# A change to a kernel

A Trainium2 kernel in raw Bass. Each change is traced through the code before it is run; then its result is given, and at the end why.

## The inputs

From the reference program:

~~~python
D_MODEL = 2048
BATCH = 1
SEQ = 256
DEPTH = 2
GRID_W = 64
CTX_LEN = 256
N_MIXERS = 2
N_ATTN = (DEPTH + N_MIXERS - 1) // N_MIXERS
N_CONV = DEPTH // N_MIXERS
DIFF_HEADS = 8
HEAD_DIM = 128
V_HEAD_DIM = 2 * HEAD_DIM
QK_WIDTH = DIFF_HEADS * 2 * HEAD_DIM
V_WIDTH = DIFF_HEADS * V_HEAD_DIM
QKV_WIDTH = 2 * QK_WIDTH + V_WIDTH
ROPE_THETA = 10000.0
Q_BLOCK = 128
CONV_W = 3
D_FF = 5632
N_MOD = 6
EPS = 1e-6
kernel_name = "hybrid_diffattn_shortconv_dit_trunk"
_drawn_inputs = setup_inputs
def setup_inputs(seed: int = 0) -> dict:
    key = jax.random.key(seed)
    ks = jax.random.split(key, 24)
    f32 = jnp.float32
    nrm = lambda k, shape, s: jax.random.normal(k, shape, f32) * s
    d = D_MODEL
    return {
        "x": nrm(ks[0], (BATCH, SEQ, d), 1.0),
        "c": nrm(ks[1], (BATCH, d), 1.0),
        "ctx": nrm(ks[2], (BATCH, CTX_LEN, d), 1.0),
        "c_ctx": nrm(ks[3], (d,), 1.0),
        "w_ada": nrm(ks[4], (DEPTH, d, N_MOD * d), 0.5 * d ** -0.5),
        "b_ada": nrm(ks[5], (DEPTH, N_MOD * d), 0.02),
        "attn_w_qkv": nrm(ks[6], (N_ATTN, d, QKV_WIDTH), d ** -0.5),
        "attn_w_o": nrm(ks[7], (N_ATTN, V_WIDTH, d), V_WIDTH ** -0.5),
        "attn_lambda_q1": nrm(ks[8], (N_ATTN, HEAD_DIM), 0.1),
        "attn_lambda_k1": nrm(ks[9], (N_ATTN, HEAD_DIM), 0.1),
        "attn_lambda_q2": nrm(ks[10], (N_ATTN, HEAD_DIM), 0.1),
        "attn_lambda_k2": nrm(ks[11], (N_ATTN, HEAD_DIM), 0.1),
        "attn_subln_gain": 1.0 + nrm(ks[12], (N_ATTN, V_HEAD_DIM), 0.02),
        "sconv_w_in": nrm(ks[13], (N_CONV, d, 3 * d), d ** -0.5),
        "sconv_conv": nrm(ks[14], (N_CONV, CONV_W, d), CONV_W ** -0.5),
        "sconv_w_out": nrm(ks[15], (N_CONV, d, d), d ** -0.5),
        "ffn_w_up": nrm(ks[16], (DEPTH, d, 2 * D_FF), d ** -0.5),
        "ffn_conv": nrm(ks[17], (DEPTH, CONV_W, 2 * D_FF), CONV_W ** -0.5),
        "ffn_w_down": nrm(ks[18], (DEPTH, D_FF, d), D_FF ** -0.5),
        "final_gain": 1.0 + nrm(ks[19], (d,), 0.02),
    }
def setup_inputs(seed=0):
    import zlib
    import numpy as np
    out = dict(_drawn_inputs(seed))
    spreads = {}
    factors = {'attn_lambda_q1': 5.025,
     'attn_lambda_k1': 6.644,
     'attn_lambda_q2': 5.146,
     'attn_lambda_k2': 4.212,
     'attn_subln_gain': 8.0,
     'final_gain': 2.919}
    for name, (base, spread) in spreads.items():
        noise = np.random.default_rng([zlib.crc32(name.encode()), seed]).standard_normal(out[name].shape)
        drawn = base * np.exp(spread * noise) if base else spread * noise
        out[name] = __import__('jax').numpy.asarray(drawn.astype(out[name].dtype))
    for name, factor in factors.items():
        out[name] = (out[name] * factor).astype(out[name].dtype)
    return out
~~~

## The kernel

This version passes the check below. Parts that the changes do not touch are left out, as marked.

~~~python
import concourse.bass as bass
from concourse import mybir
from contextlib import ExitStack
import math
F32 = mybir.dt.float32
F32R = mybir.dt.float32r
ACT = mybir.ActivationFunctionType
ALU = mybir.AluOpType
AX_X = mybir.AxisListType.X
P = 128
D = 2048
T = 256
KT = D // P
HEADS = 8
# ... lines 15 to 64 left out
def ada_vec(j):
    if isinstance(j, int) and j >= 16:
# ... lines 67 to 77 left out
def program(nc, x, c, ctx_in, c_ctx, w_ada, b_ada, w_qkv, w_o, lq1, lk1, lq2, lk2, subln, w_in, conv_in,
# ... lines 79 to 86 left out
    with ExitStack() as scope:
# ... lines 88 to 98 left out
        def at(name, shape, dt, offset):
            return nc.alloc_sbuf_tensor_at(name, shape, dt, offset=offset)
# ... lines 101 to 139 left out
        k_t = at("k_t", [P, 2 * HEADS, 2 * T], F32, at_u + 32 * KB)
# ... lines 141 to 189 left out
        o_sum = little("o_sum", [P, 2, HEADS])
        o_inv = little("o_inv", [P, 2, HEADS])
        o_rstd = little("o_rstd", [P, 2, HEADS])
        assert small[0] <= nc.sbuf_usable_end, (small[0], nc.sbuf_usable_end)
        ps = scope.enter_context(nc.psum_tensor("ps", [P, 8, 512], F32))
# ... lines 195 to 234 left out
        at_made, at_copied, o_made, o_copied, o_squared = (
            sem("at_made"), sem("at_copied"), sem("o_made"), sem("o_copied"), sem("o_squared"))
        o_var, o_inverted, o_root, o_normed, o_turned, o_gained, o_hi = (
            sem("o_var"), sem("o_inverted"), sem("o_root"), sem("o_normed"), sem("o_turned"), sem("o_gained"), sem("o_hi"))
# ... lines 239 to 242 left out
        def wait(eng, s, n):
            if isinstance(n, int) and n <= 0:
                return
            eng.wait_ge(s, n)
        def first(i, h):
            return isinstance(i, int) and i == 0 and h == 0
# ... lines 249 to 268 left out
        def in_up(phase, i, n):
            broad = 16 * i + n - 16 if isinstance(i, int) else -1
# ... lines 271 to 273 left out
        def _(sp):
# ... lines 275 to 334 left out
            with sp.Fori(1, 9) as n:
                for h, first in ((0, D), (1, 2 * D), (2, 0)):
                    for k in range(4):
                        load(3 * n + (UNITS["sin"] // 4 + h - 3), k, in_w, 4 * k, 4, n * SLAB + (first - SLAB))
# ... lines 339 to 346 left out
        def _(pool):
# ... lines 348 to 362 left out
            def ada_slab(j, layer, col, slots=ADA_SLOTS):
                for q in range(8):
                    if isinstance(j, int) and j == ADA_WIDE[0] and q == 0:
# ... lines 366 to 370 left out
                    if isinstance(j, int) and j == ADA_WIDE[0] and q == 3:
# ... lines 372 to 421 left out
        def _(se):
# ... lines 423 to 454 left out
                                                scale=table[:, SC1 + k:SC1 + k + 1], bias=table[:, SH1 + k:SH1 + k + 1])
                last.then_inc(h_made, 1)
                se.wait_ge(h_made, 2 * g + (m + 1))
                nc.scalar.activation(dst[:, 4 * g:4 * g + 4, 0:T], xn[:, 4 * g:4 * g + 4, :], ACT.Copy).then_inc(h_hi, 1)
            def hi(quad, slot, n_tiles=KU):
                se.wait_ge(raw_full[slot], 16 * quad + 16)
                wait(se, w_used, 4 * quad + slot - 3)
                nc.scalar.activation(w_hi[:, slot, 0:n_tiles, :], raw[:, slot, 0:n_tiles, :], ACT.Copy).then_inc(hi_made, 1)
            square_rows(0, x_loaded, x_tok)
            se.wait_ge(rows_rstd, 1)
            for t in range(2):
                nc.scalar.activation(x_tok[:, t, :], x_tok[:, t, :], ACT.Copy, scale=row_rstd[:, t:t + 1]).then_inc(rows_normed, 1)
            keep_tokens(0, xn_l, xn_kept)
            copy_rows(0)
            hi(0, 0)
            modulate(0, 0)
            hi(0, 1)
            square_rows(1, ctx_loaded, ctx_tok)
            se.wait_ge(vecs_turned, 1)
            def keep_v(n):
                slab = n // 2
                se.wait_ge(w_used, n + 1)
                bank = task_bank(n)
                nc.scalar.activation(v_rows[:, 2 * (n % 2):2 * (n % 2) + 2, slab * VSLAB:(slab + 1) * VSLAB], ps[:, bank:bank + 2, :], ACT.Copy
                                     ).then_inc(v_kept, 1)
            for g in range(4):
                for u in range(8):
                    n = 8 * g + u
                    if n + 2 < V_UNITS:
                        hi((n + 2) // 4, (n + 2) % 4)
                    if n == 1:
                        keep_tokens(1, xn_c, ctx_kept)
                        modulate(0, 1)
                    if 2 <= n < 10:
                        keep_v(n - 2)
                    if u == 6 and g < 3:
                        copy_rows(g + 1)
                    if n == 3:
                        se.wait_ge(lam_summed, 1)
                        nc.scalar.activation(lam_exp[:, :], ps[:, 7, 16:18], ACT.Exp).then_inc(lam_exped, 1)
                    if u == 7 and g < 3:
                        modulate(g + 1, 0)
                        modulate(g + 1, 1)
            def copy_a(phase, s, bank, dst, per_slab=4):
                if phase == "o" and isinstance(s, int) and s == 0:
                    se.wait_ge(w_used, UNITS["o"] + O_FIRST.index((0, 3)) + 1)
                else:
                    se.wait_ge(w_used, per_slab * s + (UNITS[phase] + per_slab))
                nc.scalar.activation(dst, ps[:, bank:bank + 2, 0:T], ACT.Copy).then_inc(a_copied, 1)
            def rotate(n):
                se.wait_ge(acc_read, n + 1)
                for d in range(4):
                    last = nc.scalar.activation(rot[32 * d:32 * d + 32, :, :], y_qk[32 * (d ^ 1):32 * (d ^ 1) + 32, :, :], ACT.Copy)
                last.then_inc(rot_made, 1)
            def k_point(k, s, h):
                if k == 2:
                    se.wait_ge(w_used, 4 * s + (UNITS["k"] + 4))
                    nc.scalar.activation(k_t[:, bass.ds(2 * s, 2), T:2 * T], ps[:, 2:4, 0:T], ACT.Copy).then_inc(ctx_copied, 1)
                    wait(se, rope_done, s)
                    copy_a("k", s, 4 * h, y_qk[:, :, :])
                if k == 3:
                    rotate(s + SLABS["k"])
            def q_point(s, h):
                se.wait_ge(rope_done, s + 8)
                copy_a("q", s, 2 * h, y_qk[:, :, :])
                rotate(s + SLABS["q"])
            def res_point(k, phase, s, h, n_res, per_slab=4):
                if k == 2:
                    wait(se, res_made, s + n_res)
                    copy_a(phase, s, 2 * h, y[:, :, :], per_slab)
                if k == 3:
                    se.wait_ge(res_made, s + (n_res + 1))
                    wait(se, sq_added, s + n_res)
                    nc.scalar.activation(part_c[:, :, :], res[:, bass.ds(2 * s, 2), :], ACT.Square).then_inc(sq_made, 1)
                    if phase == "dn1":
                        gained(s)
                    else:
                        n_norm = ("o", "dn0", "so").index(phase)
                        for m in range(2):
                            last = nc.scalar.activation(plain_u[n_norm][:, bass.ds(2 * s + m, 1), 0, 0:T], res[:, bass.ds(2 * s + m, 1), :], ACT.Copy,
                                                        scale=vec[:, bass.ds(2 * s + (NORMS[n_norm][0] + m), 1)])
                        last.then_inc(u_hi_made, 1)
            def gained(s):
                wait(se, fin_turned, s)
                for m in range(2):
                    last = nc.scalar.activation(part_a[:, m, :], res[:, bass.ds(2 * s + m, 1), :], ACT.Copy,
                                                scale=vec[:, bass.ds(2 * s + (FGAIN + m), 1)])
                last.then_inc(fin_gained, 1)
            def keep_rows(s, h):
                se.wait_ge(fin_turned, s + 1)
                nc.scalar.activation(out_tok[:, :, bass.ds(2 * P * s, 2 * P)],
                                     ps[:, 4 + h, :].rearrange("p (t f) -> p t f", t=2), ACT.Copy).then_inc(fin_kept, 1)
            def shift_hi(n_norm):
                sh = vec[:, NORMS[n_norm][1]:NORMS[n_norm][1] + KT].unsqueeze(2).broadcast_to([P, KT, SHIFTS])
                nc.scalar.activation(plain_u[n_norm][:, :, 0, T:T + SHIFTS], sh, ACT.Copy).then_inc(sh_hi_made, 1)
            def norm_root(n_norm):
                se.wait_ge(inv_made, n_norm + 1)
                nc.scalar.activation(part_c[:, 1, :], part_c[:, 0, :], ACT.Sqrt).then_inc(rstd_made, 1)
            def norm_hi(n_norm, n):
                dst, src = (xs_sin, xm_sin) if n_norm == 1 else (xs, xm)
                se.wait_ge(xm_made, n + (8 * n_norm + 1))
                for m in range(2):
                    last = nc.scalar.activation(dst[:, 2 * n + m, 0:T], src[:, 2 * n + m, T:2 * T], ACT.Identity,
                                                bias=vec[:, 2 * n + NORMS[n_norm][1] + m:2 * n + NORMS[n_norm][1] + m + 1])
                last.then_inc(xh_hi, 1)
            def norm_point(n_norm, u):
                if u == 5:
                    norm_root(n_norm)
                if u in (6, 7, 8, 9):
                    norm_hi(n_norm, 2 * u - 12)
                    norm_hi(n_norm, 2 * u - 11)
            def up_copy(phase, j, which, h):
                wait(se, taps_done, 2 * j + (TAPS[phase] + which))
                copy_a(phase, 2 * j + which, 2 * h, y[:, :, :])
            def up_mid(phase, j, which, part):
                se.wait_ge(acc_read, 2 * j + (SLABS[phase] + which + 1))
                for m in range(2):
                    last = nc.scalar.activation(part[:, m, :], y[:, m, :], ACT.Copy,
                                                scale=vec[:, bass.ds(2 * j + tap_column(phase, which, m, 1), 1)])
                last.then_inc(taps_mid, 1)
            def up_silu(phase, j):
                se.wait_ge(taps_done, 2 * j + (TAPS[phase] + 1))
                nc.scalar.activation(part_a[:, :, :], part_a[:, :, :], ACT.Silu).then_inc(silu_made, 1)
            def up_hi(phase, j):
                se.wait_ge(gated, j + (PAIRS[phase] + 1))
                nc.scalar.activation(act[:, bass.ds(2 * j, 2), 0:T], part_a[:, :, :], ACT.Copy).then_inc(act_hi_made, 1)
            def g_point(k, phase, j, h):
                if k == 2 and not (isinstance(j, int) and j == 0):
                    up_copy(phase, j, 0, h)
                if k == 3:
                    wait(se, act_made, j + PAIRS[phase])
                    up_mid(phase, j, 0, part_a)
            def v_up_point(k, phase, j, h):
                if k == 0:
                    up_silu(phase, j)
                if k == 2 and not (isinstance(j, int) and j == 0):
                    up_copy(phase, j, 1, h)
                if k == 3:
                    up_mid(phase, j, 1, part_b)
            def k_pair(i):
                for h in range(2):
                    for k in range(4):
                        hi(2 * i + (UNITS["k"] // 4 + h), k)
                        if not first(i, h):
                            k_point(k, 2 * i + (h - 1), 1 - h)
            loop(se, 4, k_pair)
            def exponentials(h, t):
                n = 2 * h + t
                se.wait_ge(neg_made, n + 1)
                wait(se, at_made, n)
                for b in range(2):
                    nc.scalar.activation(probs[:, b, :], ps[:, 4 + b, :], ACT.Exp, scale=SCALE, bias=s_neg[:, b:b + 1],
                                         accum_out=s_sum[:, b:b + 1]).then_inc(exp_done, 1)
            def keep_a(h, t):
                n = 2 * h + t
                se.wait_ge(at_made, n + 1)
                wait(se, o_made, n - 1)
                nc.scalar.activation(a_t[:, t, :], ps[:, 6, :], ACT.Copy).then_inc(at_copied, 1)
            def square_o(h, parity):
                for t in range(2):
                    n = 2 * h + t
                    se.wait_ge(o_copied, n + 1)
                    wait(se, o_squared, n)
                    nc.scalar.activation(o_square[:, :], o_rows[:, parity, t, :], ACT.Square,
                                         accum_out=o_sum[:, t, bass.ds(h, 1)]).then_inc(o_squared, 1)
            def root(h):
                se.wait_ge(o_inverted, h + 1)
                nc.scalar.activation(o_rstd[:, :, bass.ds(h, 1)], o_inv[:, :, bass.ds(h, 1)], ACT.Sqrt).then_inc(o_root, 1)
            def gain(h):
                se.wait_ge(o_turned, h + 1)
                se.wait_ge(xs_ready, h + 8)
                for m in range(2):
                    last = nc.scalar.activation(o_feat[:, m, :], ps[:, 6, T * m:T * m + T], ACT.Copy, scale=gain_o[:, m:m + 1])
                last.then_inc(o_gained, 1)
                se.wait_ge(o_gained, h + 1)
                nc.scalar.activation(heads_out[:, bass.ds(2 * h, 2), 0:T], o_feat[:, :, :], ACT.Copy).then_inc(o_hi, 1)
            def attention_point(k, h, parity):
                at = lambda m: not isinstance(h, int) or 0 <= h + m < HEADS
                if k == 0:
                    if at(-1):
                        keep_a(h + (-1), 1)
                    if at(0):
                        exponentials(h, 0)
                if k == 1 and at(-2):
                    root(h + (-2))
                if k == 2 and at(0):
                    keep_a(h, 0)
                    exponentials(h, 1)
                if k == 3:
                    if at(-2):
                        gain(h + (-2))
                    if at(-1):
                        square_o(h + (-1), 1 - parity)
            def q_pair(i):
                for h in range(2):
                    for k in range(4):
                        hi(2 * i + (UNITS["q"] // 4 + h), k)
                        if first(i, h):
                            k_point(k, 7, 1)
                        elif k == 2:
                            q_point(2 * i + (h - 1), 1 - h)
                        attention_point(k, 2 * i + (h - 2), h)
            pair_loop(se, q_pair)
            def keep_x(*parts):
                if parts[0] == 0:
                    se.wait_ge(ada_step, 16 * ADA_WIDE[1])
                for n in parts:
                    se.wait_ge(xt_turned, n + 1)
                    nc.scalar.activation(res[:, 2 * n:2 * n + 2, :], ps[:, 4 + n % 2, :].rearrange("p (k t) -> p k t", k=2), ACT.Copy).then_inc(xt_kept, 1)
            o_hi_unit = lambda n: hi(UNITS["o"] // 4 + n // 4, n % 4)
            for k in range(4):
                o_hi_unit(k)
                if k == 2:
                    q_point(7, 1)
                attention_point(k, 6, 0)
            attention_point(0, 7, 1)
            attention_point(1, 7, 1)
            o_hi_unit(4)
            attention_point(2, 7, 1)
            attention_point(3, 7, 1)
            o_hi_unit(5)
            attention_point(0, 8, 0)
            keep_x(0, 1)
            attention_point(1, 8, 0)
            o_hi_unit(6)
            attention_point(3, 8, 0)
            attention_point(1, 9, 1)
            o_hi_unit(7)
            attention_point(3, 9, 1)
            keep_x(2, 3, 4, 5, 6, 7)
            se.wait_ge(ada_added, 12)
            def o_pair(i):
                for h in range(2):
                    for k in range(4):
                        hi(2 * i + (UNITS["o"] // 4 + h), k)
                        if isinstance(i, int) and h == 0 and k < 2:
                            res_point(k + 2, "o", 0, 0, RES["o"])
                        res_point(k, "o", 2 * i + (h - 1), 1 - h, RES["o"])
            o_loop(se, o_pair)
            def up(phase, last_res, n_norm):
                def four(i):
                    for p in range(2):
                        for h in range(2):
                            for k in range(4):
                                hi(4 * i + (UNITS[phase] // 4 + 2 * p + h), k)
                                if first(i, p + h):
                                    if k == 0:
                                        shift_hi(n_norm)
                                    last_res(k)
                                elif h == 0:
                                    v_up_point(k, phase, 2 * i + (p - 1), 1)
                                else:
                                    g_point(k, phase, 2 * i + p, 0)
                                    if k == 1 and not first(i, p):
                                        up_hi(phase, 2 * i + (p - 1))
                                if isinstance(i, int) and i == 0:
                                    norm_point(n_norm, 8 * p + 4 * h + k)
                up_loop(se, phase, four)
            def down(phase, up_phase):
                def pair(i):
                    for h in range(2):
                        for k in range(12):
                            hi(6 * i + (UNITS[phase] // 4 + 3 * h + k // 4), k % 4, down_tiles(k)[1])
                            if first(i, h):
                                v_up_point(k, up_phase, FT // 2 - 1, 1)
                                if k == 5:
                                    up_hi(up_phase, FT // 2 - 1)
                            else:
                                res_point(k, phase, 2 * i + (h - 1), 1 - h, RES[phase], 12)
                                if phase == "dn1" and k == 8:
                                    keep_rows(2 * i + (h - 1), 1 - h)
                loop(se, 4, pair)
            def o_tail(k):
                res_point(k, "o", 7, 1, RES["o"])
            up("up0", o_tail, 0)
            se.wait_ge(broad_added, 4)
            down("dn0", "up0")
            def sin_point(k, j, h, which):
                if which == 0:
                    if k == 2 and not (isinstance(j, int) and j == 0):
                        wait(se, gx_made, j)
                        copy_a("sin", 3 * j, 2 * h, part_a[:, :, :])
                elif which == 1:
                    if k == 2 and not (isinstance(j, int) and j == 0):
# ... lines 739 to 754 left out
            def sin_six(i):
                for n in range(6):
                    for k in range(4):
                        hi(6 * i + (UNITS["sin"] // 4 + n), k)
                        if first(i, n):
# ... lines 760 to 767 left out
                        if isinstance(i, int) and i == 0:
                            norm_point(1, 4 * n + k)
            pair_loop(se, sin_six)
            def so_pair(i):
                for h in range(2):
                    for k in range(4):
                        if first(i, h - 1) and k == 3:
                            se.wait_ge(broad_added, 8)
                        hi(2 * i + (UNITS["so"] // 4 + h), k)
                        if first(i, h):
# ... lines 778 to 796 left out
        def _(ve):
# ... lines 798 to 900 left out
            def ada_chunk(j, q, sums=ada_sum, buffers=1, sum_buffers=None):
                if isinstance(j, int) and j < ADA_WIDE[0]:
# ... lines 903 to 923 left out
            def ada_add(j, bank=6, folded=None):
                ve.wait_ge(ada_reduced, j + 1)
                v = vec[:, bass.ds(ada_vec(j), 4)]
                if isinstance(j, int) and j < ADA_WIDE[0]:
# ... lines 928 to 995 left out
            def rope(r, dst, n_slabs, between=None):
                if isinstance(r, int) and r == 0:
# ... lines 998 to 1014 left out
            def q_point(s, h, head, parity):
                at = lambda m: not isinstance(head, int) or 0 <= head + m < HEADS
                if at(-1):
                    keep_o(head + (-1), 1, 1 - parity)
                add_b(s + SLABS["q"], 2 * h, y_qk[:, :, :])
                rope(s + 8, q_head[:, h, :, :], s + SLABS["q"], (lambda: row_max(head, 1)) if at(0) else None)
            def res_point(k, phase, s, h, gate):
# ... lines 1022 to 1030 left out
                if k == 3 and not (isinstance(s, int) and s == 7):
                    n = s + RES[phase]
                    ve.wait_ge(sq_made, n + 1)
                    if isinstance(s, int) and s == 0:
# ... lines 1035 to 1120 left out
            def g_point(k, phase, j, h):
                if k == 2 and isinstance(j, int) and j == 0:
# ... lines 1123 to 1127 left out
            def v_up_point(k, phase, j, h):
                if k == 2 and isinstance(j, int) and j == 0:
# ... lines 1130 to 1139 left out
            def low_pair(phase, j):
                ve.wait_ge(act_hi_made, j + (PAIRS[phase] + 1))
                nc.vector.tensor_tensor(act[:, bass.ds(2 * j, 2), T:2 * T], part_a[:, :, :], act[:, bass.ds(2 * j, 2), 0:T],
                                        ALU.subtract).then_inc(act_made, 1)
            def k_pair(i):
                for h in range(2):
                    for k in range(4):
                        lo(2 * i + (UNITS["k"] // 4 + h), k)
                        if not first(i, h):
                            k_point(k, 2 * i + (h - 1), 1 - h)
                        elif k == 0:
                            add_v(V_UNITS - 2)
                            add_v(V_UNITS - 1)
                        ada_in_pair("k", i, h, k)
            loop(ve, 4, k_pair)
            def row_max(h, t):
                n = 2 * h + t
                ve.wait_ge(scores_made, 2 * n + 2)
                nc.vector.reduce_max(s_max[:, :], ps[:, 4:6, :], AX_X).then_inc(max_made, 1)
                ve.wait_ge(max_made, n + 1)
                nc.vector.tensor_scalar(s_neg[:, :], s_max[:, :], -SCALE, None, ALU.mult).then_inc(neg_made, 1)
            def combine(h, t):
                n = 2 * h + t
                ve.wait_ge(exp_done, 2 * n + 2)
                nc.vector.reciprocal(s_inv[:, :], s_sum[:, :]).then_inc(sum_inv, 1)
                ve.wait_ge(sum_inv, n + 1)
                nc.vector.tensor_scalar(s_lam[:, :], s_inv[:, 1:2], neg_lam[:, 0:1], None, ALU.mult).then_inc(lam_scaled, 1)
                ve.wait_ge(lam_scaled, n + 1)
                nc.vector.tensor_scalar(probs[:, 1, :], probs[:, 1, :], s_lam[:, 0:1], None, ALU.mult).then_inc(p1_scaled, 1)
                ve.wait_ge(p1_scaled, n + 1)
                nc.vector.scalar_tensor_tensor(out=probs[:, 0, :], in0=probs[:, 0, :], scalar=s_inv[:, 0:1],
                                               in1=probs[:, 1, :], op0=ALU.mult, op1=ALU.add).then_inc(a_made, 1)
            def keep_o(h, t, parity):
                ve.wait_ge(o_made, 2 * h + (t + 1))
                if t == 0:
                    wait(ve, o_turned, h - 1)
                nc.vector.tensor_copy(o_rows[:, parity, t, :], ps[:, 7, 0:T]).then_inc(o_copied, 1)
            def invert(h):
                ve.wait_ge(o_squared, 2 * h + 2)
                v = o_sum[:, :, bass.ds(h, 1)]
                nc.vector.tensor_scalar(v, v, 1.0 / T, EPS, ALU.mult, ALU.add).then_inc(o_var, 1)
                ve.wait_ge(o_var, h + 1)
                nc.vector.reciprocal(o_inv[:, :, bass.ds(h, 1)], v).then_inc(o_inverted, 1)
            def scale_o(h, parity):
                ve.wait_ge(o_root, h + 1)
                ve.wait_ge(o_copied, 2 * h + 2)
                for t in range(2):
                    o = o_rows[:, parity, t, :]
                    last = nc.vector.tensor_scalar(o, o, o_rstd[:, t, bass.ds(h, 1)], None, ALU.mult)
                last.then_inc(o_normed, 1)
            def low_o(h):
                ve.wait_ge(o_hi, h + 1)
                nc.vector.tensor_tensor(heads_out[:, bass.ds(2 * h, 2), T:2 * T], o_feat[:, :, :], heads_out[:, bass.ds(2 * h, 2), 0:T],
                                        ALU.subtract).then_inc(xs_ready, 1)
            def attention_point(k, h, parity, begun=False):
                at = lambda m: not isinstance(h, int) or 0 <= h + m < HEADS
                if k == 0:
                    if at(-2):
                        invert(h + (-2))
                    if at(0):
                        row_max(h, 0)
                        combine(h, 0)
                if k == 1 and at(-2):
                    scale_o(h + (-2), parity)
                if k == 2:
                    if at(-1) and not begun:
                        keep_o(h + (-1), 1, 1 - parity)
                    if at(0):
                        if not begun:
                            row_max(h, 1)
                        combine(h, 1)
                if k == 3:
                    if at(0):
                        keep_o(h, 0, parity)
                    if at(-2):
                        low_o(h + (-2))
            def q_pair(i):
                for h in range(2):
                    for k in range(4):
                        lo(2 * i + (UNITS["q"] // 4 + h), k)
                        if first(i, h):
                            k_point(k, 7, 1)
                        elif k == 2:
                            q_point(2 * i + (h - 1), 1 - h, 2 * i + (h - 2), h)
                        if first(i, 0) and 4 * h + k == 3:
                            ada_add(ADA_O - 1)
                        attention_point(k, 2 * i + (h - 2), h, k == 2 and not first(i, h))
            ve.wait_ge(lam_made, 1)
            pair_loop(ve, q_pair)
            o_lo_unit = lambda n: lo(UNITS["o"] // 4 + n // 4, n % 4)
            for k in range(4):
                o_lo_unit(k)
                if k == 2:
                    q_point(7, 1, 6, 0)
                attention_point(k, 6, 0, k == 2)
            attention_point(0, 7, 1)
            attention_point(1, 7, 1)
            o_lo_unit(4)
            attention_point(2, 7, 1)
            attention_point(3, 7, 1)
            o_lo_unit(5)
            attention_point(0, 8, 0)
            attention_point(1, 8, 0)
            attention_point(2, 8, 0)
            o_lo_unit(6)
            attention_point(3, 8, 0)
            attention_point(0, 9, 1)
            attention_point(1, 9, 1)
            o_lo_unit(7)
            attention_point(3, 9, 1)
            ve.wait_ge(xt_kept, 8)
            def o_pair(i):
                for h in range(2):
                    for k in range(4):
                        lo(2 * i + (UNITS["o"] // 4 + h), k)
                        if i == 1 and h == 0 and k < 2:
                            res_point(k + 2, "o", 0, 0, B0 + G1)
                        n = 8 * i + 4 * h + k - 8
                        if n % 3 == 0:
                            ada_chunk(ADA_O, n // 3)
                        if n == 23:
                            ada_add(ADA_O)
                        res_point(k, "o", 2 * i + (h - 1), 1 - h, B0 + G1)
            for i in range(1, 4):
                o_pair(i)
            def up(phase, last_res, n_norm):
                def four(i):
                    for p in range(2):
                        for h in range(2):
                            for k in range(4):
                                n = 8 * p + 4 * h + k
                                lo(4 * i + (UNITS[phase] // 4 + 2 * p + h), k)
                                if isinstance(i, int) and i == 0:
                                    norm_point(n_norm, n)
                                if first(i, p + h):
# ... lines 1275 to 1279 left out
                                else:
                                    if not first(i, p):
# ... lines 1282 to 1291 left out
            def down(phase, up_phase, gate, ada):
                def pair(i):
                    for h in range(2):
                        for k in range(12):
# ... lines 1296 to 1298 left out
                            if first(i, h):
# ... lines 1300 to 1315 left out
            def sin_point(k, j, h, which):
                n = 3 * j + (SLABS["sin"] + which)
                plain = isinstance(j, int) and j == 0
# ... lines 1319 to 1343 left out
            def sin_six(i):
                for n in range(6):
                    for k in range(4):
# ... lines 1347 to 1349 left out
                        if first(i, n):
# ... lines 1351 to 1362 left out
            def so_pair(i):
                for h in range(2):
                    for k in range(4):
                        lo(2 * i + (UNITS["so"] // 4 + h), k)
                        if first(i, h):
# ... lines 1368 to 1394 left out
        def _(pe):
# ... lines 1396 to 1465 left out
            def ada_reduce(j, sums=ada_sum, bank=6):
                pe.wait_ge(ada_step, 16 * j + 16)
                wait(pe, ada_added, j)
                for t in range(4):
                    cols = sums[:, t // 2, t % 2 * P:t % 2 * P + P] if len(sums.shape) == 3 else sums[:, P * t:P * t + P]
                    if isinstance(j, int) and j < ADA_WIDE[0]:
# ... lines 1472 to 1522 left out
            def k_unit(i, h, k):
                pe.wait_ge(lo_made, 8 * i + (UNITS["k"] + 4 * h + k + 1))
                for src, bank in ((xs, 4 * h), (cs, 2)):
                    if src is cs and k == 0:
                        if first(i, h):
# ... lines 1528 to 1555 left out
                last.then_inc(w_used, 1)
            def plain_slabs(phase, n_norm):
                pe.wait_ge(sh_made, n_norm + 1)
                for h in range(2):
                    pe.wait_ge(acc_read, SLABS[phase] + h - 1)
                    for k in range(4):
                        if h == 0:
                            pe.wait_ge(u_made, 8 * n_norm + 2 * (k + 1))
                        plain_unit(n_norm, UNITS[phase] // 4 + h, k, 2 * h)
                        if h == 0 and k == 1:
                            sum_squares(n_norm)
            def sum_squares(n_norm):
                pe.wait_ge(sq_added, 8 * n_norm + 7)
                for m in range(2):
                    mm(ps[:, 7, 0:T], ones[:, :], part_b[:, m, :], start=(m == 0), stop=False)
                pe.wait_ge(sq_made, 8 * (n_norm + 1))
                for m in range(2):
                    last = mm(ps[:, 7, 0:T], ones[:, :], part_c[:, m, :], start=False, stop=(m == 1))
                last.then_inc(sq_added, 1)
            def k_pair(i):
                for h in range(2):
                    if first(i, h):
                        pe.wait_ge(v_added, 23)
                    else:
                        wait(pe, acc_read, 2 * i + (h - 1))
                    for k in range(4):
                        k_unit(i, h, k)
                        if k == 0:
                            ada_reduce(2 * i + (ADA_K + h - 1), (ada_sum_b, ada_sum)[h])
            loop(pe, 4, k_pair)
            def scores(h, t, parity):
                n = 2 * h + t
                if t == 0:
                    pe.wait_ge(rope_done, h + 9)
                wait(pe, exp_done, 2 * n)
                for b in range(2):
                    mm(ps[:, 4 + b, :], q_head[:, parity, b, P * t:P * t + P], k_t[:, bass.ds(2 * h + b, 1), :],
                       start=True, stop=True).then_inc(scores_made, 1)
            def turn_a(h, t):
                n = 2 * h + t
                pe.wait_ge(a_made, n + 1)
                wait(pe, at_copied, n)
                for k in range(4):
                    last = nc.tensor.transpose(ps[:, 6, P * k:P * k + P], probs[:, 0, P * k:P * k + P], ident[:, :])
                last.then_inc(at_made, 1)
            def weigh(h, t):
                n = 2 * h + t
                pe.wait_ge(at_copied, n + 1)
                wait(pe, o_copied, n)
                for k in range(4):
                    last = mm(ps[:, 7, 0:T], a_t[:, t, P * k:P * k + P], v_rows[:, k, bass.ds(T * h, T)],
                              start=(k == 0), stop=(k == 3))
                last.then_inc(o_made, 1)
            def turn_o(h, parity):
                pe.wait_ge(o_normed, h + 1)
                for m in range(2):
                    for t in range(2):
                        last = nc.tensor.transpose(ps[:, 6, T * m + P * t:T * m + P * t + P],
                                                   o_rows[:, parity, t, P * m:P * m + P], ident[:, :])
                last.then_inc(o_turned, 1)
            def attention_point(k, h, parity):
                at = lambda m: not isinstance(h, int) or 0 <= h + m < HEADS
                if k == 0 and at(0):
                    if isinstance(h, int) and h == 0:
                        pe.wait_ge(ada_added, ADA_O)
                    turn_a(h, 0)
                    scores(h, 1, parity)
                if k == 1:
                    if at(0):
                        weigh(h, 0)
                    if at(-2):
                        turn_o(h + (-2), parity)
                if k == 2:
                    if at(0):
                        wait(pe, o_gained, h - 1)
                        turn_a(h, 1)
                    if at(1):
                        scores(h + 1, 0, 1 - parity)
                if k == 3 and at(0):
                    weigh(h, 1)
            def q_pair(i):
                for h in range(2):
                    if first(i, h):
                        pe.wait_ge(acc_read, SLABS["q"] - 1)
                    elif first(i, h - 1):
                        pe.wait_ge(ctx_read, 8)
                    else:
                        pe.wait_ge(acc_read, 2 * i + (SLABS["q"] + h - 1))
                    for k in range(4):
                        unit(2 * i + (UNITS["q"] // 4 + h), k, 2 * h, xs, 4 * k, 4, k == 0, k == 3)
                        if first(i, 0) and 4 * h + k == 0:
                            ada_reduce(ADA_O - 1, ada_sum_b)
                        attention_point(k, 2 * i + (h - 2), h)
            pair_loop(pe, q_pair)
            def turn_x(*parts):
                pe.wait_ge(xt_loaded, 16)
                for n in parts:
                    wait(pe, xt_kept, n - 1)
                    for k in range(2):
                        for t in range(2):
                            last = nc.tensor.transpose(ps[:, 4 + n % 2, T * k + P * t:T * k + P * t + P],
                                                       x_again[:, t, P * (2 * n + k):P * (2 * n + k) + P], ident[:, :])
                    last.then_inc(xt_turned, 1)
            def o_unit(n):
                slab, k = O_FIRST[n]
                pe.wait_ge(xs_ready, 8 + 2 * (k + 1))
                if k == 0:
                    pe.wait_ge(acc_read, SLABS["o"] - 1 + slab)
                unit(UNITS["o"] // 4 + n // 4, n % 4, 2 * slab, heads_out, 4 * k, 4, k == 0, k == 3)
            attention_point(0, 6, 0)
            o_unit(0)
            attention_point(1, 6, 0)
            attention_point(2, 6, 0)
            o_unit(1)
            attention_point(3, 6, 0)
            attention_point(0, 7, 1)
            o_unit(2)
            attention_point(1, 7, 1)
            o_unit(3)
            attention_point(2, 7, 1)
            turn_x(0, 1)
            attention_point(3, 7, 1)
            attention_point(1, 8, 0)
            o_unit(4)
            pe.wait_ge(o_gained, 7)
            attention_point(1, 9, 1)
            turn_x(2, 3)
            o_unit(5)
            turn_x(4, 5)
            o_unit(6)
            turn_x(6, 7)
            o_unit(7)
            def narrow(phase, i, src, ready):
                for h in range(2):
                    if first(i, h - 1):
                        pe.wait_ge(acc_read, SLABS[phase])
                    elif not first(i, h):
                        pe.wait_ge(acc_read, 2 * i + (SLABS[phase] + h - 1))
                    for k in range(4):
                        if first(i, h):
                            ready(k)
                        unit(2 * i + (UNITS[phase] // 4 + h), k, 2 * h, src, 4 * k, 4, k == 0, k == 3)
                        n = 8 * i + 4 * h + k
                        if phase == "o" and n == 8 + 22:
                            ada_reduce(ADA_O)
                        if phase == "so" and n in (13, 29):
                            ada_reduce(ADA_SO + n // 29)
            for i in range(1, 4):
                narrow("o", i, heads_out, None)
            def up(phase, n_ready, n_norm):
                plain_slabs(phase, n_norm)
                def four(i):
                    for p in range(2):
                        for h in range(2):
                            g = 2 * p + h
                            if isinstance(i, int) and i == 0 and p == 0:
                                continue
                            pe.wait_ge(acc_read, 4 * i + (SLABS[phase] + g - 1))
                            for k in range(4):
                                if first(i, g - 2):
                                    pe.wait_ge(xs_ready, n_ready + 2 * (k + 1))
                                unit(4 * i + (UNITS[phase] // 4 + g), k, 2 * h, xs, 4 * k, 4, k == 0, k == 3)
                                broad, spread = in_up(phase, i, 4 * g + k)
                                broad_turn(0 if phase == "up0" else 2, broad)
                                if phase == "up0":
                                    spread_reduce("up0", spread)
                up_loop(pe, phase, four)
            def turn_rows(s, h):
                pe.wait_ge(fin_gained, s + 1)
                wait(pe, fin_kept, s - 1)
                for t in range(2):
                    for m in range(2):
                        last = nc.tensor.transpose(ps[:, 4 + h, T * t + P * m:T * t + P * m + P], part_a[:, m, P * t:P * t + P], ident[:, :])
                last.then_inc(fin_turned, 1)
            def down(phase, ada):
                def pair(i):
                    for h in range(2):
                        if first(i, h) or first(i, h - 1):
                            pe.wait_ge(acc_read, SLABS[phase] + h - 1)
                        else:
                            pe.wait_ge(acc_read, 2 * i + (SLABS[phase] + h - 1))
                        for k in range(12):
                            tile, n = down_tiles(k)
                            if first(i, h) and k in (0, 11):
                                pe.wait_ge(act_made, PAIRS_END[phase] - (1 if k == 0 else 0))
                            unit(6 * i + (UNITS[phase] // 4 + 3 * h + k // 4), k % 4, 2 * h, act, tile, n, k == 0, k == 11)
                            if phase == "dn1" and k == 4 and not first(i, h):
# ... lines 1743 to 1753 left out
            def sin_six(i):
                for n in range(6):
                    if isinstance(i, int) and i == 0 and n < 2:
                        continue
                    pe.wait_ge(acc_read, 6 * i + (SLABS["sin"] + n - 1))
                    for k in range(4):
                        if first(i, n - 2):
# ... lines 1761 to 1825 left out
~~~

## The check

Each version is built for the chip and then run in the instruction-level simulator with its race detector on. The run must end, and the outputs must be finite and agree with the reference within bounds. A version can fail by a data race, a semaphore race, a deadlock, NaN or inf, wrong values, a read of memory that it has not written, or a refusal by the build. The simulator fills memory that was never written with NaN and refuses most reads of bytes that still belong to an earlier tile.

## Change 1, to the kernel above

~~~diff
--- before.py
+++ after.py
@@ -1198,6 +1198,9 @@
                         invert(h + (-2))
                     if at(0):
                         row_max(h, 0)
+                    if at(-1):
+                        keep_o(h + (-1), 0, 1 - parity)
+                    if at(0):
                         combine(h, 0)
                 if k == 1 and at(-2):
                     scale_o(h + (-2), parity)
@@ -1209,8 +1212,6 @@
                             row_max(h, 1)
                         combine(h, 1)
                 if k == 3:
-                    if at(0):
-                        keep_o(h, 0, parity)
                     if at(-2):
                         low_o(h + (-2))
             def q_pair(i):
@@ -1615,24 +1616,23 @@
                 last.then_inc(o_turned, 1)
             def attention_point(k, h, parity):
                 at = lambda m: not isinstance(h, int) or 0 <= h + m < HEADS
+                if k == 0 and at(-1):
+                    weigh(h + (-1), 1)
                 if k == 0 and at(0):
                     if isinstance(h, int) and h == 0:
                         pe.wait_ge(ada_added, ADA_O)
                     turn_a(h, 0)
                     scores(h, 1, parity)
                 if k == 1:
-                    if at(0):
-                        weigh(h, 0)
                     if at(-2):
                         turn_o(h + (-2), parity)
                 if k == 2:
                     if at(0):
+                        weigh(h, 0)
                         wait(pe, o_gained, h - 1)
                         turn_a(h, 1)
                     if at(1):
                         scores(h + 1, 0, 1 - parity)
-                if k == 3 and at(0):
-                    weigh(h, 1)
             def q_pair(i):
                 for h in range(2):
                     if first(i, h):
@@ -1675,6 +1675,7 @@
             attention_point(2, 7, 1)
             turn_x(0, 1)
             attention_point(3, 7, 1)
+            attention_point(0, 8, 0)
             attention_point(1, 8, 0)
             o_unit(4)
             pe.wait_ge(o_gained, 7)
~~~

### Trace

1. Hunks in order.
 - VectorE k == 0: `keep_o(h + (-1), 0, 1 - parity)` goes between `row_max(h, 0)` and `combine(h, 0)`. It reads bank 7, writes `o_rows` and increments `o_copied`.
 - VectorE k == 3: `keep_o(h, 0, parity)` is removed.
 - TensorE `attention_point`: `weigh(h-1, 1)` moves from k == 3 of its own head to k == 0 of the next. `weigh(h, 0)` moves from k == 1 to the start of k == 2. These touch bank 7, `a_t`, `o_made`, and the waits on `at_copied` and `o_copied`.
 - TensorE tail: `attention_point(0, 8, 0)` is added, so that `weigh(7, 1)` is issued.

2. Parity and count of the moved `keep_o`. At point h, `1 - parity` is the parity of head h-1, so `o_rows` has the same half as before. Head 7 is kept at `attention_point(0, 8, 0)` and its second half at `(2, 8, 0)`, so `o_copied` still ends at 16. Order t=0 then t=1 is kept. Its wait `o_turned, h - 1`, taken for head h-1, asks for h-2, met by `turn_o(h-3)` at k == 1 of point h-1. That half is free.

3. Does the new order make a cycle? Take h=2.
 - TensorE k=0: `weigh(1,1)` waits `at_copied` 4 and `o_copied` 3. `keep_a(1,1)` on ScalarE k=0 waits `at_made` 4 (`turn_a(1,1)`, k=2 of point 1) and `o_made` 2, both earlier.
 - `keep_o(1,0)` gives `o_copied` 3. It waits `o_made` 3 from `weigh(1,0)`, issued at k=2 of point 1. `row_max(2,0)` ahead of it needs `scores_made` 10, from `scores(2,0)` at the same k=2. `invert(0)` needs `o_squared` 2, from `square_o(0)` at k=3 of point 1.
 - `weigh(2,0)` at k=2 waits `at_copied` 5 and `o_copied` 4. `keep_o(1,1)` in VectorE `q_point` waits `o_made` 4, already given by `weigh(1,1)`. `keep_a(2,0)` waits `at_made` 5 and `o_made` 3.
 - `turn_a(2,1)` waits `o_gained` 1 from `gain(0)` at ScalarE k=3. Ahead of that stand `exponentials(2,1)`, needing `scores(2,1)` and `at_made` 5, and `gain`'s own `o_turned` 1.
 Every producer lies ahead, so no cycle appears.

4. Tail. `weigh(7,1)` waits `at_copied` 16 (`keep_a(7,1)` in ScalarE `attention_point(0, 8, 0)`) and `o_copied` 15 (VectorE `attention_point(0, 8, 0)`). `turn_x(0, 1)` before it uses banks 4 and 5, whose last exponentials are behind `a_made` 16, awaited by `turn_a(7,1)`. The counts close.

5. Waits that left with the block at k == 1. The removed `weigh(h, 0)` carried `pe.wait_ge(at_copied, n + 1)`, that is 2h+1, directly before `turn_o(h + (-2), parity)`. Who else protects bank 6 there? `turn_a(h,0)` writes all 512 columns of `ps[:, 6, ...]`; `turn_o` writes the same 512 columns. Between them the reader is `keep_a(h,0)`, `ps[:, 6, :]` into `a_t[:, 0, :]`.

6. Run h=2. TensorE k=0: `turn_a(2,0)` waits `a_made` 5 and `at_copied` 4, and raises `at_made` to 5. Then `scores(2,1)`, the k=1 weight unit, and `turn_o(0)`, whose only wait is `o_normed` 1. Does `o_normed` imply `at_copied` 5? It comes from `scale_o(0)`, waiting `o_root` 1 and `o_copied` 2. `o_root` comes from `root(0)` at ScalarE k == 1, while `keep_a(2,0)` is at ScalarE k == 2, later in that queue. VectorE reaches `scale_o` after `combine(2,0)`, which waits on `exp_done`, not on `at_copied`. The k=1 unit needs `hi` and `lo` work for k=1, also ahead of `keep_a(2,0)`. Nothing orders the read before the overwrite.

7. Likely timing. Before `keep_a(2,0)`, ScalarE must do `hi` for k=2 and `q_point`, whose `rotate` waits `acc_read` from the k=2 VectorE point. `turn_o(0)` needs only k=1 work, so it probably lands first, leaving o rows where a's transpose stood; `weigh(2,0)` would then use wrong weights. The Trainium skill's PSUM page says two engines accessing one bank and quadrant at once is a collision, and that the hardware does not arbitrate. The same gap repeats for each later head through 7.

8. Bank 7 alone: `weigh` still waits `o_copied` n, and `keep_o` waits `o_made`, so that bank remains ordered. `a_t` slot t is rewritten by `keep_a` after `o_made` n-1, which covers the prior reader of that slot.

9. Weighing: no cycle, no unwritten read, legal operands. The fault is the unordered TensorE write and ScalarE read of bank 6, first met at head 2. Wrong values would follow, but the race detector is expected to report the conflict first.

Verdict before the run: it fails with a data race (chance of passing: 4 in 100).

### Result

The version failed with a data race.

~~~text
PsumBankConflict: PSUM bank conflict (core 0): Activation READ(ps) and the earlier PE WRITE(ps) both use PSUM bank 6, partitions 0-31, and nothing orders them: the earlier instruction is PE instruction #2362 and engine Activation is only synchronized with PE instructions through #2343.
Prior Instruction I-13451 :  PE Matmult wait:S[o_normed]>=R[PE_tmp_13364] out=[dt.float32@ps_set+3072:[[4096, 128], [1, 128]]] in=[dt.float32@ident_101_set:[[128, 128], [1, 128]], dt.float32@o_rows_86_set:[[1024, 128], [1, 128]]] start_tensor_calc=True stop_tensor_calc=True is_transpose=True tile_size=(128, 128) tile_position=(0, 0) 
Current Instruction I-2053 : ACT Activation wait:S[o_made]>=R[Activation_tmp_2050] out=[dt.float32@a_t_82_set:[[1024, 128], [1, 512]]] in=[dt.float32@ps_set+3072:[[4096, 128], [1, 512]], 0, 1, 0] func=ActivationFunctionType.Copy  update:S[at_copied]++1
~~~

## Trying a fix

Steps 5 and 6 already found this fault: the PE transpose into ps+3072, bank 6, waits only `o_normed`, while the Activation read that fills `a_t` and raises `at_copied` is unordered with it, Activation knowing PE only through #2343, not #2362. Restore the count 2h+1 before `turn_o`, keeping `weigh` where change 1 put it.

~~~diff
--- before.py
+++ after.py
@@ -1626,4 +1626,6 @@
                 if k == 1:
                     if at(-2):
+                        if at(0):
+                            pe.wait_ge(at_copied, 2 * h + 1)
                         turn_o(h + (-2), parity)
                 if k == 2:
~~~

`keep_a(h, 0)` now finishes reading bank 6 before `turn_o` writes it. The new risk is a cycle, but that read needs only `turn_a(h, 0)`, `weigh(h - 1, 0)` and queue work the old `weigh(h, 0)` wait also covered; `gain`, which needs `turn_o`, stands later. Heads 8 and 9 skip the wait, since `weigh(7, 1)` has already awaited 16. Left-out memory overlaps remain a smaller risk. Chance of passing: 87 in 100.

The patched version passed the check.

The run confirms that the restored wait orders the bank 6 read before `turn_o`, and that the moved `weigh` and `keep_o` calls pass with it; the patched version was not run on a chip. The patch cures the fault. It takes back a part of change 1: where it guards `turn_o` in `q_pair`, PE again waits for `keep_a(h, 0)` before the k == 2 unit. For heads 2 to 7 `turn_o` could instead follow `weigh(h, 0)`, before the `o_gained` wait; points 8 and 9, which have no k == 2 call on PE, would keep theirs at k == 1. That version was not run. "Heads 8 and 9" are points; heads end at 7.

## Why change 1 failed

Two engines that touch one PSUM bank and quadrant need an order between them; the message applies this rule. In the passing kernel `weigh(h, 0)` stood directly ahead of `turn_o(h + (-2), parity)` and carried the wait that protected it, though `weigh` itself never touches that bank.

The gap would exist on a chip too: where `turn_o` lands first, `weigh` uses overwritten weights, and where the two accesses overlap in time, the PSUM page says they are not arbitrated and raise an error.

The trace in hindsight. Steps 5 and 6 decided it, and the recount for h=2 holds.

Step 7's timing guess leaned on `add_b`, whose body is left out; in the failing run the PE write came first. Steps 3 and 4 found no cycle, and the patched version ran to its end with the moved blocks in place, so the counts close there. The failing version stopped at the conflict, so its wrong values were not seen.

To carry over. When a block moves later on its engine's queue, list the waits it carried and check whether any instruction that it used to precede relied on them, even for memory that the moved block never touches; here that was the next write to PSUM bank 6.
